# A change to a kernel

A Trainium2 kernel in Tile for eight cores. Each change is traced through the code before it is run; then its result is given, and at the end why.

## The inputs

From the reference program:

~~~python
D_MODEL = 1024
BATCH = 1
SEQ = 1024
DEPTH = 1
D_PLE = 256
CONV_WIDTH = 4
NORM_EPS = 1e-6
RG_WIDTH = D_MODEL // 2
RG_BLOCKS = 8
RG_BLOCK = RG_WIDTH // RG_BLOCKS
RG_C = 8.0
GDN_HEADS = 8
GDN_DK = 128
GDN_DV = 128
GDN_KEY = GDN_HEADS * GDN_DK
GDN_VAL = GDN_HEADS * GDN_DV
GDN_CHUNK = 64
S5_WIDTH = D_MODEL // 2
S5_GROUP = 16
S5_GROUPS = S5_WIDTH // S5_GROUP
S5_STATE = 64
D_MIX = RG_WIDTH + GDN_VAL + S5_WIDTH
N_IN = 2 * RG_WIDTH + 2 * GDN_KEY + 2 * GDN_VAL + 2 * GDN_HEADS + 2 * S5_WIDTH
kernel_name = 'hymba_style_rglru_gdn_s5_hybrid'
_first_inputs = setup_float32
_narrow_inputs = setup_float32
~~~

The reference program's inputs, by name, type and shape, before any split over the cores:

~~~text
x: bfloat16 [1, 1024, 1024]
p: bfloat16 [1, 1, 1024, 256]
norm_g: bfloat16 [1, 1024]
w_in: bfloat16 [1, 1024, 6160]
rg_conv_w: bfloat16 [1, 4, 512]
rg_conv_b: bfloat16 [1, 512]
rg_w_a: bfloat16 [1, 8, 64, 64]
rg_b_a: bfloat16 [1, 512]
rg_w_x: bfloat16 [1, 8, 64, 64]
rg_b_x: bfloat16 [1, 512]
rg_lambda: bfloat16 [1, 512]
gdn_conv_w: bfloat16 [1, 4, 3072]
gdn_a_log: bfloat16 [1, 8]
gdn_dt_bias: bfloat16 [1, 8]
gdn_norm_g: bfloat16 [1, 128]
s5_a_re: bfloat16 [1, 32, 64]
s5_a_im: bfloat16 [1, 32, 64]
s5_b_re: bfloat16 [1, 32, 64, 16]
s5_b_im: bfloat16 [1, 32, 64, 16]
s5_c_re: bfloat16 [1, 32, 16, 64]
s5_c_im: bfloat16 [1, 32, 16, 64]
s5_d: bfloat16 [1, 512]
s5_log_dt: bfloat16 [1, 32]
s5_w_glu: bfloat16 [1, 512, 512]
s5_b_glu: bfloat16 [1, 512]
w_out: bfloat16 [1, 2048, 1024]
ple_norm_g: bfloat16 [1, 1024]
ple_w_gate: bfloat16 [1, 1024, 1024]
ple_w_proj: bfloat16 [1, 256, 1024]
final_norm_g: bfloat16 [1024]
~~~

## The kernel

This version passes the check below. Parts that the changes do not touch are left out, as marked.

~~~python
import numpy as np
import concourse.bass as bass
from concourse import mybir
from concourse.kernels.custom_comms.mesh import tile_mesh_allgather_device, tile_mesh_alltoall_device
F32 = mybir.dt.float32
BF = mybir.dt.bfloat16
FH = mybir.dt.float16
ACT = mybir.ActivationFunctionType
OP = mybir.AluOpType
ALL = [list(range(8))]
CORES = ("core_a", "core_b", "hbm")
EPS = 1e-6
TWO_PI = 6.283185
def input_shard_spec():
    c = CORES
    return {
        "p": (None, None, c, None),
        "rg_conv_w": (None, None, c),
        "rg_conv_b": (None, c),
        "rg_w_a": (None, c, None, None),
        "rg_b_a": (None, c),
        "rg_w_x": (None, c, None, None),
        "rg_b_x": (None, c),
        "rg_lambda": (None, c),
        "gdn_a_log": (None, c),
        "gdn_dt_bias": (None, c),
        "s5_a_re": (None, c, None),
        "s5_a_im": (None, c, None),
        "s5_b_re": (None, c, None, None),
        "s5_b_im": (None, c, None, None),
        "s5_c_re": (None, c, None, None),
        "s5_c_im": (None, c, None, None),
        "s5_d": (None, c),
        "s5_log_dt": (None, c),
    }
def _consts():
    P = np.arange(128)
    loc = P % 64
    j64 = np.arange(64)
    cols = {}
    cols["ident"] = np.eye(128)
    cols["ctab"] = np.repeat(np.arange(128)[None], 128, 0).astype(float)
    cols["jtab"] = np.repeat(np.arange(9)[None], 128, 0).astype(float)
    sel = np.zeros((128, 256))
    for pr in range(2):
        for m in range(128):
            sel[2 * pr + m // 64, pr * 128 + m] = 1
    cols["sel"] = sel
    cols["i2"] = (loc[:, None] == j64[None, :]).astype(float)
    cols["lgt"] = (P[:, None] > P[None, :]).astype(float)
    cols["ucum"] = (P[:, None] <= P[None, :]).astype(float)
    cols["neg"] = np.where(P[:, None] <= P[None, :], 0.0, -30000.0)
    cols["ones"] = np.ones((128, 128))
    lv = []
    for b in (1, 2, 4, 8, 16, 32):
        j, i = loc[:, None], j64[None, :]
        lv.append(((i // (2 * b)) == (j // (2 * b))) & ((i // b) % 2 == 1) & ((j // b) % 2 == 0))
    cols["lev"] = np.concatenate(lv, 1).astype(float)
    E = np.zeros((128, 4, 240))
    for g in range(4):
        for c in range(16):
            E[64 + 16 * g + c, g, 112 + c] = 1
    cols["esel"] = E.reshape(128, -1)
    F = np.zeros((128, 8, 112))
    for t in range(8):
        for c in range(16):
            F[16 * t + c, t, 48 + c] = 0.5
    cols["fsel"] = F.reshape(128, -1)
    off, o, arr = {}, 0, []
    for k, v in cols.items():
        off[k] = (o, v.shape[1])
        o += v.shape[1]
        arr.append(v)
    return np.ascontiguousarray(np.concatenate(arr, 1).astype(np.float16)), off
def kernel(tc, ins, outs):
    nc = tc.nc
    V, S, G, T = nc.vector, nc.scalar, nc.gpsimd, nc.tensor
    pid = nc.partition_id()
    carr, coff = _consts()
    cdram = nc.inline_tensor(carr, name="consts")
    out = outs[0]
    with (
        tc.tile_pool(name="cst", bufs=1) as cst,
        tc.tile_pool(name="wk", bufs=2) as wk,
        tc.psum_pool(name="ps", bufs=4) as pp,
    ):
        _n = [0]
        def sb(shape, dt, name, tag=None):
            return cst.tile(shape, dt, name=name, tag=tag or name)
        def wt(shape, dt, tag, bufs=2):
            _n[0] += 1
            return wk.tile(shape, dt, name=f"{tag}_{_n[0]}", tag=tag, bufs=bufs)
        def ps(shape, tag="pa"):
            _n[0] += 1
            return pp.tile(shape, F32, name=f"ps_{_n[0]}", tag=tag, bufs={"pa": 4, "pb": 2, "pc": 2}[tag])
        with tc.block(schedule_with_timeline_sim=True):
            cc = sb([128, carr.shape[1]], FH, "cc")
            def C(name, a=0, b=None):
                o, w = coff[name]
                return cc[:, o + a : o + (w if b is None else b)]
            def bc(ap, shape):
                return ap.to_broadcast(shape)
            ident = C("ident")
            ones1 = C("ones")[0:1, :]
            x_own = sb([128, 1024], BF, "x_own")
            pA = sb([16, 128], BF, "pA")
            pG = sb([12, 128], BF, "pG")
            pS = sb([16, 128], BF, "pS")
            V.memset(pS[:], 0.0)
            ldt = sb([4, 1], BF, "ldt")
            gdp = sb([128, 2], BF, "gdp")
            bs = sb([128, 2, 2, 16], BF, "bs")
            cs = sb([16, 2, 4, 64], BF, "cs")
            wax = sb([64, 128], BF, "wax")
            gng = sb([128, 128], BF, "gng")
            fgb = sb([128, 1024], BF, "fgb")
            bgl = sb([1, 512], BF, "bgl")
            w_k = sb([128, 8, 130], BF, "w_k")
            wmx = sb([128, 512], BF, "wmx")
            V.memset(wmx[:], 0.0)
            w_sb = sb([128, 8, 512], BF, "w_sb", "w_sb")
            w_u = sb([128, 8, 128], BF, "w_u")
            w_rs = sb([128, 8, 1024], BF, "w_rs")
            w_glu = sb([128, 8, 512], BF, "w_glu")
            w_pj = sb([128, 2, 1024], BF, "w_pj")
            p_sb = sb([128, 256], BF, "p_sb")
            w_in = ins["w_in"][0].rearrange("(k p) n -> p k n", p=128)
            wo = ins["w_out"][0]
            gcw = ins["gdn_conv_w"][0]
            def w_load(eng, tile, dst, src, w):
                eng.dma_start(
                    out=tile[:, :, dst : dst + w], in_=w_in[:, :, bass.ds(pid * w + src, w)],
                    allow_slow_non_contiguous=True,
                )
            SY, AC, PL = nc.sync, nc.scalar, nc.gpsimd
            c0 = 521
            SY.dma_start(out=x_own[:], in_=ins["x"][0][bass.ds(pid * 128, 128), :])
            AC.dma_start(out=cc[:, 0:c0], in_=cdram[:, 0:c0])
            AC.dma_start(out=pA[0:8, :], in_=ins["norm_g"][0].rearrange("(k c) -> k c", c=128))
            AC.dma_start(out=pA[8:16, :], in_=ins["ple_norm_g"][0].rearrange("(k c) -> k c", c=128))
            AC.dma_start(out=ldt[:], in_=ins["s5_log_dt"][0][:, None])
            PL.dma_start(out=pS[0:2, :], in_=ins["s5_a_re"][0].rearrange("(a g) n -> a (g n)", a=2))
            PL.dma_start(out=pS[2:4, :], in_=ins["s5_a_im"][0].rearrange("(a g) n -> a (g n)", a=2))
            PL.dma_start(out=pS[11:12, 0:64], in_=ins["rg_lambda"][:, :])
            PL.dma_start(out=pS[4:8, 0:64], in_=ins["rg_conv_w"][0])
            PL.dma_start(out=pS[8:9, 0:64], in_=ins["rg_conv_b"][:, :])
            PL.dma_start(out=pS[9:10, 0:64], in_=ins["rg_b_a"][:, :])
            PL.dma_start(out=pS[10:11, 0:64], in_=ins["rg_b_x"][:, :])
            PL.dma_start(out=pS[12:16, 0:16], in_=ins["s5_d"][0].rearrange("(g c) -> g c", c=16))
            w_load(SY, w_k, 128, 5120, 1)
            w_load(SY, w_k, 129, 5128, 1)
            w_load(SY, w_k, 0, 2048, 128)
            for part in range(3):
                SY.dma_start(out=pG[4 * part : 4 * part + 4, :], in_=gcw[:, bass.ds(pid * 128 + part * 1024, 128)])
            w_load(SY, w_u, 64, 5136, 64)
            w_load(SY, w_u, 0, 0, 64)
            for i, nm in enumerate(("re", "im")):
                SY.dma_start(out=bs[:, i], in_=ins["s5_b_" + nm][0].rearrange("(a g) n c -> (g n) a c", a=2))
                SY.dma_start(out=cs[:, i], in_=ins["s5_c_" + nm][0].rearrange("g c n -> c g n"))
            SY.dma_start(out=gdp[:, 0:1], in_=ins["gdn_a_log"][0].partition_broadcast(128))
            SY.dma_start(out=gdp[:, 1:2], in_=ins["gdn_dt_bias"][0].partition_broadcast(128))
            SY.dma_start(out=cc[:, c0:], in_=cdram[:, c0:])
            SY.dma_start(out=wax[:, 0:64], in_=ins["rg_w_a"][0, 0])
            SY.dma_start(out=wax[:, 64:128], in_=ins["rg_w_x"][0, 0])
            SY.dma_start(out=gng[:], in_=ins["gdn_norm_g"][0].partition_broadcast(128))
            SY.dma_start(out=bgl[:], in_=ins["s5_b_glu"][:, :])
            expm = sb([128, 8], F32, "expm")
            V.memset(expm[:], -0.5)
            eulr = sb([128, 2], F32, "eulr")
            V.memset(eulr[:], float(np.e))
            def rsqrt(out_ap, in_ap, mul, eps, tag):
                w = in_ap.shape[1]
                t_ = wt([128, w], F32, tag)
                G.tensor_scalar(out=t_[:], in0=in_ap, scalar1=float(mul), scalar2=float(eps), op0=OP.mult, op1=OP.add)
                G.tensor_tensor(out=out_ap, in0=t_[:], in1=expm[:, 0:w], op=OP.pow)
            ssx = sb([128, 2], F32, "ssx")
            junk = sb([128, 1024], BF, "junk", "kt")
            V.scalar_tensor_tensor(out=junk[:], in0=x_own[:], scalar=1.0, in1=x_own[:], op0=OP.mult, op1=OP.mult, accum_out=ssx[:, 0:1])
            epst = sb([128, 1], F32, "epst")
            V.memset(epst[:], EPS)
            S.activation(out=ssx[:, 1:2], in_=ssx[:, 0:1], func=ACT.Sqrt, scale=1.0 / 1024, bias=epst[:])
            V.reciprocal(out=ssx[:, 1:2], in_=ssx[:, 1:2])
            dgx = sb([128, 128], BF, "dgx")
            V.tensor_scalar(out=dgx[:], in0=ident, scalar1=ssx[:, 1:2], scalar2=None, op0=OP.mult)
            pcA = sb([128, 16], F32, "pcA")
            pt = ps([128, 16])
            T.matmul(pt[:], pA[:], C("ident", 0, 16)[0:16, :], start=True, stop=True)
            V.tensor_copy(pcA[:], pt[:])
            hno = [sb([128, 4, 128], BF, f"hno{i}") for i in range(2)]
            hn = [sb([128, 8, 4, 128], BF, f"hn{i}") for i in range(2)]
            for hh in range(2):
                pt = ps([128, 4, 128])
                for k in range(4):
                    kk = hh * 4 + k
                    T.matmul(pt[:, k, :], x_own[:, kk * 128 : kk * 128 + 128], dgx[:], start=True, stop=True)
                V.tensor_tensor(out=hno[hh][:], in0=pt[:], in1=bc(pcA[:, hh * 4 : hh * 4 + 4][:, :, None], [128, 4, 128]), op=OP.mult)
                tile_mesh_allgather_device(
                    tc, hn[hh][:].rearrange("p r k t -> p r (k t)"), hno[hh][:].rearrange("p k t -> p (k t)"),
                    "R p f -> S p R f", replica_groups=ALL, stream=f"hn{hh}",
                )
            pw = ps([128, 512], "pb")
            for _ in range(4):
                T.matmul(pw[:], wmx[:, 0:128], wmx[:], start=True, stop=True)
            for _ in range(11):
                T.matmul(pw[:], hno[1][:, 0, :], hno[1][:].rearrange("p a b -> p (a b)"), start=True, stop=True)
            def gate(dst, src):
                V.tensor_copy(dst, src)
            gate(w_sb[0:1, 0, 0:512:64], hno[1][0:1, 0, 0:8])
            for dst, src, w in ((256, 512, 64), (320, 5648, 64), (128, 3072, 128), (0, 1024, 128), (384, 4096, 128)):
                w_load(SY, w_sb, dst, src, w)
            gate(p_sb[0:1, 0:1], hno[1][0:1, 0, 0:1])
            gate(w_pj[0:1, 0, 0:1], hno[1][0:1, 0, 0:1])
            gate(w_glu[64:65, 0, 0:1], hno[1][64:65, 0, 0:1])
            gate(w_rs[0:1, 0, 0:1], hno[1][0:1, 0, 0:1])
            gate(w_rs[64:65, 0, 0:1], hno[1][64:65, 0, 0:1])
            gate(fgb[0:1, 0:1], hno[1][0:1, 0, 0:1])
            SY.dma_start(out=p_sb[:], in_=ins["p"][0, 0])
            SY.dma_start(out=w_pj[:], in_=ins["ple_w_proj"][0].rearrange("(k p) n -> p k n", p=128))
            SY.dma_start(out=w_glu[64:128], in_=ins["s5_w_glu"][0].rearrange("(k p) n -> p k n", p=64))
            SY.dma_start(out=w_rs[0:64], in_=wo[0:512].rearrange("(k p) n -> p k n", p=64))
            SY.dma_start(out=w_rs[64:128], in_=wo[1536:2048].rearrange("(k p) n -> p k n", p=64))
            SY.dma_start(out=fgb[:], in_=ins["final_norm_g"][:].partition_broadcast(128))
            pcG = sb([128, 12], F32, "pcG")
            pt = ps([128, 12])
            T.matmul(pt[:], pG[:], C("ident", 0, 12)[0:12, :], start=True, stop=True)
            V.tensor_copy(pcG[:], pt[:])
            dconv = sb([128, 12, 128], BF, "dconv")
            for i in (4, 5, 6, 7, 0, 1, 2, 3, 8, 9, 10, 11):
                V.tensor_scalar(out=dconv[:, i, :], in0=ident, scalar1=pcG[:, i : i + 1], scalar2=0.5, op0=OP.mult, op1=OP.mult)
            pcS = sb([128, 16], F32, "pcS")
            pt = ps([128, 16], "pc")
            T.matmul(pt[:], pS[:], C("ident", 0, 16)[0:16, :], start=True, stop=True)
            V.tensor_copy(pcS[:], pt[:])
            lg = sb([128, 2], F32, "lg")
            pt = ps([128, 2], "pc")
            for pr in range(2):
                T.matmul(pt[:, pr : pr + 1], C("sel", pr * 128, pr * 128 + 128)[0:4, :], ldt[:], start=True, stop=True)
            dt_ = sb([128, 2], F32, "dt_")
            V.tensor_copy(lg[:], pt[:])
            G.tensor_tensor(out=dt_[:], in0=eulr[:], in1=lg[:], op=OP.pow)
            nea = sb([128, 1], F32, "nea")
            gdf = sb([128, 2], F32, "gdf")
            V.tensor_copy(gdf[:], gdp[:])
            G.tensor_tensor(out=nea[:], in0=eulr[:, 0:1], in1=gdf[:, 0:1], op=OP.pow)
            qkvT = sb([128, 3, 1027], BF, "qkvT")
            uT = sb([128, 1027], BF, "uT")
            V.memset(qkvT[:, :, 0:3], 0.0)
            V.memset(uT[:, 0:3], 0.0)
            sg2 = sb([128, 1024], BF, "sg2")
            zsb = sb([128, 8, 128], BF, "zsb")
            ab = sb([128, 8, 2], F32, "ab")
            def proj(w, c, hf, tag):
                pt = ps([128, 512], tag)
                for k in range(8):
                    T.matmul(pt[:], w[:, k, c : c + 128], hn[k // 4][:, hf * 4 : hf * 4 + 4, k % 4, :], start=(k == 0), stop=(k == 7))
                return pt
            def proj_z(t):
                pt = ps([128, 4, 128], "pb")
                for tt in range(4):
                    for k in range(8):
                        T.matmul(pt[:, tt, :], hn[k // 4][:, t + tt, k % 4, :], w_sb[:, k, 384:512], start=(k == 0), stop=(k == 7))
                S.copy(zsb[:, t : t + 4, :], pt[:])
            def proj_qkv(w, c, ct, hf, tag):
                pt = proj(w, c, hf, tag)
                dst = qkvT[:, ct, 3 + hf * 512 : 515 + hf * 512]
                if hf == 0:
                    V.tensor_copy(dst, pt[:])
                else:
                    S.copy(dst, pt[:])
            kps = [ps([128, 512]) for _ in range(2)]
            abp = ps([128, 8, 2])
            for hf in range(2):
                for k in range(4):
                    T.matmul(kps[hf][:], w_k[:, k, 0:128], hn[0][:, hf * 4 : hf * 4 + 4, k, :], start=(k == 0), stop=False)
            pw = ps([128, 512], "pb")
# ... lines 276 to 311 left out
            DT = sb([128, 8, 128], FH, "DT")
# ... lines 313 to 325 left out
            r5 = sb([128, 5, 8], F32, "r5")
            def conv(part, hf, tag="pa"):
                pt = ps([128, 4, 128], tag)
                for tt in range(4):
                    t = hf * 4 + tt
                    for j in range(4):
                        T.matmul(pt[:, tt, :], qkvT[:, part, t * 128 + j : t * 128 + j + 128], dconv[:, part * 4 + j, :], start=(j == 0), stop=(j == 3))
                th = wt([128, 4, 128], BF, "thc")
                S.activation(out=th[:], in_=pt[:], func=ACT.Tanh)
                V.scalar_tensor_tensor(out=sil[:, part, hf * 4 : hf * 4 + 4, :], in0=th[:], scalar=1.0, in1=pt[:], op0=OP.add, op1=OP.mult)
            def scale(eng, dst, part, t, col):
                if eng is S:
                    return S.activation(out=dst, in_=sil[:, part, t, :], func=ACT.Copy, scale=col[:, t : t + 1])
                eng.tensor_scalar(out=dst, in0=sil[:, part, t, :], scalar1=col[:, t : t + 1], scalar2=None, op0=OP.mult)
            def transp(i, src, hf, tag="pa"):
                pt = ps([128, 4, 128], tag)
                for tt in range(4):
                    T.matmul(pt[:, tt, :], src[:, hf * 4 + tt, :], ident, start=True, stop=True)
                dst = tT[:, i, hf * 512 : hf * 512 + 512].rearrange("p (a b) -> p a b", a=4)
                S.copy(dst, pt[:])
            NT = sb([128, 8, 128], FH, "NT")
            AqT = sb([128, 8, 128], FH, "AqT")
            TT = sb([128, 8, 64], FH, "TT")
            TM = sb([128, 8, 64], FH, "TM")
            XP = sb([128, 8, 64], FH, "XP")
            XQ = sb([128, 8, 64], FH, "XQ")
            TF = sb([128, 8, 128], FH, "TF")
# ... lines 353 to 360 left out
            for hf in range(2):
                tl = range(hf * 4, hf * 4 + 4)
                hs = slice(hf * 4, hf * 4 + 4)
                for t in tl:
                    j1 = wt([128, 128], BF, "jk")
                    if t % 2:
                        V.scalar_tensor_tensor(out=j1[:], in0=sil[:, 1, t, :], scalar=1.0, in1=sil[:, 1, t, :], op0=OP.mult, op1=OP.mult, accum_out=ssq[:, 1, t : t + 1])
                    else:
                        S.activation(out=j1[:], in_=sil[:, 1, t, :], func=ACT.Square, accum_out=ssq[:, 1, t : t + 1])
                rsqrt(rr[:, 1, hs], ssq[:, 1, hs], 1.0, EPS, "rs4")
# ... lines 371 to 402 left out
            for l in range(1, 6):
                for hf in range(2):
# ... lines 405 to 420 left out
                    if l < 5:
                        V.tensor_copy(TT[:, hs], p2[:])
                    else:
                        for r in halves:
                            V.tensor_copy(TF[r, hs, r], p2[r])
# ... lines 426 to 445 left out
            MAG = 12582912.0
            def frac(dst, src, shape, tag, bufs=2):
                r = wt(shape, F32, tag, bufs)
                V.tensor_scalar(out=r[:], in0=src, scalar1=MAG, scalar2=None, op0=OP.add)
                V.tensor_scalar(out=r[:], in0=r[:], scalar1=MAG, scalar2=None, op0=OP.subtract)
                V.tensor_tensor(out=dst, in0=src, in1=r[:], op=OP.subtract)
# ... lines 452 to 540 left out
            BT = sb([128, 4, 128], BF, "BT")
# ... lines 542 to 559 left out
            for s in range(8):
                nc.sync.dma_start(out=toep[16 * (7 - s) : 16 * (7 - s) + 16, :, 16 * s : 128], in_=krow[:, :, 0 : 128 - 16 * s])
            rgp = sb([64, 8], F32, "rgp")
            V.tensor_scalar(out=rgp[:, 4:5], in0=spx[0:64, 2, 8:9], scalar1=-4.0, scalar2=None, op0=OP.mult)
            V.tensor_scalar(out=rgp[:, 5:6], in0=spx[0:64, 2, 8:9], scalar1=4.0, scalar2=None, op0=OP.mult)
            V.tensor_scalar(out=rgp[:, 6:8], in0=pcS[0:64, 9:11], scalar1=0.5, scalar2=None, op0=OP.mult)
            for hf in range(2):
                pt = proj(w_u, 0, hf, "pb")
                (V.tensor_copy if hf == 0 else S.copy)(uT[:, 3 + hf * 512 : 515 + hf * 512], pt[:])
            for hf in range(2):
                pt = proj(w_sb, 256, hf, "pb")
# ... lines 571 to 612 left out
            U = sb([128, 4, 128], BF, "U")
# ... lines 614 to 642 left out
            t7 = sb([128, 2, 128], F32, "t7")
            t8 = sb([128, 2, 128], F32, "t8")
            V.tensor_tensor(out=t7[:], in0=wsc[:, 0], in1=cosT, op=OP.mult)
            G.tensor_tensor(out=t5[:], in0=wsc[:, 1], in1=sinT, op=OP.mult)
            V.tensor_tensor(out=xs[:, 0, :, 1:129], in0=t7[:], in1=t5[:], op=OP.subtract)
            V.tensor_tensor(out=t8[:], in0=wsc[:, 0], in1=sinT, op=OP.mult)
            G.tensor_tensor(out=t6[:], in0=wsc[:, 1], in1=cosT, op=OP.mult)
            V.tensor_tensor(out=xs[:, 1, :, 1:129], in0=t8[:], in1=t6[:], op=OP.add)
            yp = ps([128, 4, 128], "pc")
            for g in range(4):
                pr, r0 = g // 2, (g % 2) * 64
                T.matmul(yp[:, g, :], toep[:, g, :], U[:, g, :], start=True, stop=False)
                T.matmul(yp[:, g, :], clr[:, g, 1:9, :], xs[:, 0, pr, 0:128], start=False, stop=False)
                T.matmul(yp[:, g, :], ncli[:, g, 1:9, :], xs[:, 1, pr, 0:128], start=False, stop=True)
            ysb = rgB[:, 0:512].rearrange("p (a b) -> p a b", a=4)
            y3 = rgB[:, 512:1024].rearrange("p (a b) -> p a b", a=4)
            z5 = sb([128, 4, 128], BF, "z5")
            S.copy(ysb[:], yp[:])
            V.tensor_tensor(out=y3[:], in0=ysb[:], in1=ysb[:], op=OP.mult)
            V.tensor_scalar(out=y3[:], in0=y3[:], scalar1=0.044715, scalar2=1.0, op0=OP.mult, op1=OP.add)
            V.tensor_tensor(out=y3[:], in0=y3[:], in1=ysb[:], op=OP.mult)
            S.activation(out=y3[:], in_=y3[:], func=ACT.Tanh, scale=float(np.sqrt(2 / np.pi)))
            V.scalar_tensor_tensor(out=z5[:], in0=y3[:], scalar=1.0, in1=ysb[:], op0=OP.add, op1=OP.mult)
            for hh in range(2):
                pt = ps([128, 4, 128], "pc")
                for tq in range(4):
                    t = hh * 4 + tq
                    for g in range(4):
                        o = t * 112 + 48 - 16 * g
                        T.matmul(pt[64:128, tq, :], C("fsel", o, o + 64), z5[:, g, :], start=(g == 0), stop=(g == 3))
                dst = sRS[64:128, :, 0:128].rearrange("p s (c t) -> p t s c", t=8)[:, hh * 4 : hh * 4 + 4]
                S.copy(dst, pt[64:128].rearrange("p t (s c) -> p t s c", s=8))
            V.scalar_tensor_tensor(out=sRS[64:128, :, 128:256], in0=sRS[64:128, :, 0:128], scalar=0.25, in1=sg2[64:128].rearrange("p (s t) -> p s t", s=8), op0=OP.mult, op1=OP.mult)
            rRS = sb([128, 8, 256], BF, "rRS", "qkvT")
            tile_mesh_alltoall_device(tc, rRS[:], sRS[:], replica_groups=ALL, stream="rs")
            for hf in range(2):
                proj_qkv(w_sb, 128, 2, hf, "pb")
            for hf in range(2):
                proj_qkv(w_sb, 0, 0, hf, "pb")
            for hf in range(2):
                conv(2, hf, "pb")
                for t in range(hf * 4, hf * 4 + 4):
                    scale(V, wuin[:, t, 0:128], 1, t, r5[:, 3])
                    scale(S, wuin[:, t, 128:256], 2, t, sqb)
                    scale(S, kdec[:, t, :], 1, t, r5[:, 4])
            for hf in range(2):
                conv(0, hf, "pb")
            for hf in range(2):
                hs = slice(hf * 4, hf * 4 + 4)
                for t in range(hf * 4, hf * 4 + 4):
                    j1 = wt([128, 128], BF, "jq")
                    S.activation(out=j1[:], in_=sil[:, 0, t, :], func=ACT.Square, accum_out=ssq[:, 0, t : t + 1])
                rsqrt(rr[:, 0, hs], ssq[:, 0, hs], 1.0, EPS, "rs4")
                G.tensor_scalar(out=r5[:, 0, hs], in0=rr[:, 0, hs], scalar1=float(128 ** -0.5), scalar2=None, op0=OP.mult)
                G.tensor_tensor(out=r5[:, 1, hs], in0=r5[:, 0, hs], in1=eg[:, hs], op=OP.mult)
            for hf in range(2):
                hs = slice(hf * 4, hf * 4 + 4)
                for t in range(hf * 4, hf * 4 + 4):
                    scale(V, qn[:, t, :], 0, t, r5[:, 0])
                    scale(S, qe[:, t, :], 0, t, r5[:, 1])
                transp(1, qn, hf, "pb")
                pt = ps([128, 4, 128], "pb")
                for tt in range(4):
                    t = hf * 4 + tt
                    sl = slice(t * 128, t * 128 + 128)
                    T.matmul(pt[:, tt, :], tT[:, 0, sl], tT[:, 1, sl], start=True, stop=True)
                V.tensor_tensor(out=AqT[:, hs], in0=pt[:], in1=DT[:, hs], op=OP.mult)
            for t in (0, 4):
                proj_z(t)
            gz = sb([128, 8, 128], BF, "gz")
            S.activation(out=gz[:], in_=zsb[:], func=ACT.Tanh, scale=0.5)
            V.scalar_tensor_tensor(out=gz[:], in0=gz[:], scalar=1.0, in1=zsb[:], op0=OP.add, op1=OP.mult)
            G.tensor_tensor(out=gz[:], in0=gz[:], in1=bc(gng[:][:, None, :], [128, 8, 128]), op=OP.mult)
            nW = sb([128, 8, 128], FH, "nW")
            Ub = sb([128, 8, 128], BF, "Ub")
            PT = sb([128, 8, 128], FH, "PT")
            QT = sb([128, 8, 128], FH, "QT")
            for t in range(0, 8, 2):
                pt = ps([128, 2, 256])
                for tt in range(2):
                    T.matmul(pt[:, tt, :], TF[:, t + tt, :], wuin[:, t + tt, :], start=True, stop=True)
                S.mul(nW[:, t : t + 2, :], pt[:, :, 0:128], -1.0)
                V.tensor_copy(Ub[:, t : t + 2, :], pt[:, :, 128:256])
            for t in range(7):
                pt = ps([128, 128])
                T.matmul(pt[:], nW[:, t, :], kdec[:, t, :], start=True, stop=True)
                V.scalar_tensor_tensor(out=PT[:, t, :], in0=ident, scalar=egl[:, t : t + 1], in1=pt[:], op0=OP.mult, op1=OP.add)
            for hf in range(2):
                pt = ps([128, 4, 128])
                for tt in range(4):
                    t = hf * 4 + tt
                    T.matmul(pt[:, tt, :], qe[:, t, :], ident, start=True, stop=False)
                    T.matmul(pt[:, tt, :], nW[:, t, :], AqT[:, t, :], start=False, stop=True)
                S.copy(QT[:, hf * 4 : hf * 4 + 4, :], pt[:])
            w_g0 = sb([128, 5, 1024], BF, "w_g0", "nt")
            w_g1 = sb([128, 3, 1024], BF, "w_g1", "sil")
            SY.dma_start(out=w_g0[:], in_=wo[512:1152].rearrange("(k p) n -> p k n", p=128))
            SY.dma_start(out=w_g1[:], in_=wo[1152:1536].rearrange("(k p) n -> p k n", p=128))
            w_gt0 = sb([128, 4, 1024], BF, "w_gt0", "hn0")
            w_gt1 = sb([128, 4, 1024], BF, "w_gt1", "hn1")
            SY.dma_start(out=w_gt0[:], in_=ins["ple_w_gate"][0, 0:512].rearrange("(k p) n -> p k n", p=128))
            SY.dma_start(out=w_gt1[:], in_=ins["ple_w_gate"][0, 512:1024].rearrange("(k p) n -> p k n", p=128))
            sG = sb([128, 8, 128], BF, "sG")
            sso = sb([128, 8], F32, "sso")
            ro = sb([128, 8], F32, "ro")
            sts = [None]
            for t in range(7):
                sps = ps([128, 128])
                T.matmul(sps[:], kdec[:, t, :], Ub[:, t, :], start=True, stop=(t == 0))
                if t:
                    T.matmul(sps[:], PT[:, t, :], sts[t][:], start=False, stop=True)
                sn = wt([128, 128], BF, "st", 8)
                V.tensor_copy(sn[:], sps[:])
                sts.append(sn)
            for hf in range(2):
                hs = slice(hf * 4, hf * 4 + 4)
                op_ = ps([128, 4, 128])
                for tt in range(4):
                    t = hf * 4 + tt
                    T.matmul(op_[:, tt, :], AqT[:, t, :], Ub[:, t, :], start=True, stop=(t == 0))
                    if t:
                        T.matmul(op_[:, tt, :], QT[:, t, :], sts[t][:], start=False, stop=True)
                for tt in range(4):
                    t = hf * 4 + tt
                    j1 = wt([128, 128], BF, "jo")
                    S.activation(out=j1[:], in_=op_[:, tt, :], func=ACT.Square, accum_out=sso[:, t : t + 1])
                yo = wt([128, 4, 128], BF, "yo", 2)
                V.tensor_tensor(out=yo[:], in0=op_[:], in1=gz[:, hs, :], op=OP.mult)
                rsqrt(ro[:, hs], sso[:, hs], 4.0 / 128, 4 * EPS, "rso")
                pt = ps([128, 4, 128])
                for tt in range(4):
                    t = hf * 4 + tt
                    dgo = wt([128, 128], BF, "dgo", 4)
                    V.tensor_scalar(out=dgo[:], in0=ident, scalar1=ro[:, t : t + 1], scalar2=None, op0=OP.mult)
                    T.matmul(pt[:, tt, :], yo[:, tt, :], dgo[:], start=True, stop=True)
                S.copy(sG[:, hs, :], pt[:])
            rG = sb([128, 8, 128], BF, "rG", "zsb")
            tile_mesh_alltoall_device(tc, rG[:], sG[:], replica_groups=ALL, stream="g")
            gls = []
            for hh in range(2):
                pt = ps([128, 4, 128], "pc")
                for b in range(4):
                    rb = hh * 4 + b
                    T.matmul(pt[64:128, b, :], bgl[:, rb * 64 : rb * 64 + 64], ones1, start=True, stop=False)
                    for k in range(8):
                        T.matmul(pt[64:128, b, :], w_glu[64:128, k, rb * 64 : rb * 64 + 64], rRS[64:128, k, 0:128], start=False, stop=(k == 7))
                gls.append(pt)
            for hh in range(2):
                th = wt([128, 4, 128], BF, "th5")
                S.activation(out=th[64:128], in_=gls[hh][64:128], func=ACT.Tanh, scale=0.5)
                V.scalar_tensor_tensor(out=rRS[64:128, hh * 4 : hh * 4 + 4, 0:128], in0=th[64:128], scalar=1.0, in1=rRS[64:128, hh * 4 : hh * 4 + 4, 128:256], op0=OP.add, op1=OP.mult)
            h1 = sb([128, 1024], F32, "h1", "wuin")[:]
            tlt = sb([128, 3, 1024], F32, "tlt", "rg3")
            h2, th2 = tlt[:, 0, :], tlt[:, 1, :]
            hb = sb([128, 1024], BF, "hb", "qe")
            st2 = sb([128, 8], F32, "st2")
            hps = [ps([128, 512], "pb") for _ in range(2)]
            for src, wf, first in ((rRS, lambda k: w_rs[:, k], True), (rG, lambda k: w_g0[:, k] if k < 5 else w_g1[:, k - 5], False)):
                for hh in range(2):
                    for k in range(8):
                        T.matmul(hps[hh][:], src[:, k, 0:128], wf(k)[:, hh * 512 : hh * 512 + 512], start=(first and k == 0), stop=(not first and k == 7))
            hT = sb([128, 8, 128], BF, "hT", "qn")
            for hh in range(2):
                sl = slice(hh * 512, hh * 512 + 512)
                V.tensor_tensor(out=h1[:, sl], in0=hps[hh][:], in1=x_own[:, sl], op=OP.add)
                S.copy(hb[:, sl], h1[:, sl])
                pt = ps([128, 4, 128])
                for k in range(4):
                    kk = hh * 4 + k
                    T.matmul(pt[:, k, :], hb[:, kk * 128 : kk * 128 + 128], ident, start=True, stop=True)
                if hh == 0:
                    V.tensor_tensor(out=hT[:, 0:4], in0=pt[:], in1=bc(pcA[:, 8:12][:, :, None], [128, 4, 128]), op=OP.mult)
                else:
                    V.tensor_tensor(out=hT[:, 4:8], in0=pt[:], in1=bc(pcA[:, 12:16][:, :, None], [128, 4, 128]), op=OP.mult)
            for hh in range(2):
                sl = slice(hh * 512, hh * 512 + 512)
                jk = wt([128, 512], BF, "thg")
                S.activation(out=jk[:], in_=h1[:, sl], func=ACT.Square, accum_out=st2[:, hh : hh + 1])
            V.tensor_tensor(out=st2[:, 2:3], in0=st2[:, 0:1], in1=st2[:, 1:2], op=OP.add)
            rsqrt(st2[:, 3:4], st2[:, 2:3], 4.0 / 1024, 4 * EPS, "rsh")
            gps = [ps([128, 512]) for _ in range(2)]
            for hh in range(2):
                for k in range(8):
                    T.matmul(gps[hh][:], hT[:, k, :], (w_gt0, w_gt1)[k // 4][:, k % 4, hh * 512 : hh * 512 + 512], start=(k == 0), stop=(k == 7))
            for hh in range(2):
                sl = slice(hh * 512, hh * 512 + 512)
                th = th2[:, sl]
                S.activation(out=th, in_=gps[hh][:], func=ACT.Tanh, scale=st2[:, 3:4])
                V.scalar_tensor_tensor(out=th, in0=th, scalar=1.0, in1=pj[:, sl], op0=OP.add, op1=OP.mult)
                V.tensor_tensor(out=h2[:, sl], in0=th, in1=h1[:, sl], op=OP.add)
                jk = wt([128, 512], BF, "thg")
                S.activation(out=jk[:], in_=h2[:, sl], func=ACT.Square, accum_out=st2[:, 4 + hh : 5 + hh])
            V.tensor_tensor(out=st2[:, 6:7], in0=st2[:, 4:5], in1=st2[:, 5:6], op=OP.add)
            rsqrt(st2[:, 7:8], st2[:, 6:7], 1.0 / 1024, EPS, "rsh")
            for hh in range(2):
                sl = slice(hh * 512, hh * 512 + 512)
                V.tensor_tensor(out=h2[:, sl], in0=h2[:, sl], in1=fgb[:, sl], op=OP.mult)
            ob = sb([128, 1024], BF, "ob", "kt")
            V.tensor_scalar(out=ob[:, 0:512], in0=h2[:, 0:512], scalar1=st2[:, 7:8], scalar2=None, op0=OP.mult)
            S.activation(out=ob[:, 512:1024], in_=h2[:, 512:1024], func=ACT.Copy, scale=st2[:, 7:8])
            every = sb([128, 8, 1024], BF, "every", "w_rs")
            tile_mesh_allgather_device(tc, every[:], ob[:], "R p f -> S p R f", replica_groups=ALL)
            nc.sync.dma_start(out=out[0].rearrange("(r p) f -> p r f", p=128), in_=every[:])
~~~

## The check

Each version is built for the chip and then run in the instruction-level simulator with its race detector on. The run must end, and the outputs must be finite and agree with the reference within bounds. A version can fail by a data race, a semaphore race, a deadlock, NaN or inf, wrong values, a read of memory that it has not written, or a refusal by the build. The simulator fills memory that was never written with NaN and refuses most reads of bytes that still belong to an earlier tile. Tile gives a tile its slot at its first write; tiles of one tag take their slots in the order in which the code first writes them, while other ready work may be reordered; a deadlock over slots is found when the kernel is built.

## Change 1, to the kernel above

~~~diff
--- before.py
+++ after.py
@@ -1,6 +1,7 @@
 import numpy as np
 import concourse.bass as bass
 from concourse import mybir
+from concourse.libnrt import PhysicalAddress, get_dma_mask_from_physical, physical_to_logical_core_id
 from concourse.kernels.custom_comms.mesh import tile_mesh_allgather_device, tile_mesh_alltoall_device
 F32 = mybir.dt.float32
 BF = mybir.dt.bfloat16
@@ -72,6 +73,8 @@
         o += v.shape[1]
         arr.append(v)
     return np.ascontiguousarray(np.concatenate(arr, 1).astype(np.float16)), off
+def _phys_table(node):
+    return {physical_to_logical_core_id(k, node): k for k in range(128)}
 def kernel(tc, ins, outs):
     nc = tc.nc
     V, S, G, T = nc.vector, nc.scalar, nc.gpsimd, nc.tensor
@@ -840,6 +843,22 @@
             ob = sb([128, 1024], BF, "ob", "kt")
             V.tensor_scalar(out=ob[:, 0:512], in0=h2[:, 0:512], scalar1=st2[:, 7:8], scalar2=None, op0=OP.mult)
             S.activation(out=ob[:, 512:1024], in_=h2[:, 512:1024], func=ACT.Copy, scale=st2[:, 7:8])
-            every = sb([128, 8, 1024], BF, "every", "w_rs")
-            tile_mesh_allgather_device(tc, every[:], ob[:], "R p f -> S p R f", replica_groups=ALL)
-            nc.sync.dma_start(out=out[0].rearrange("(r p) f -> p r f", p=128), in_=every[:])
+        every = sb([128, 8, 1024], BF, "every", "w_rs")
+        with tc.collective(replica_groups=ALL, shared_outs=[every[:]], sems=1, stream="o") as c2:
+            (recv,) = c2.sems
+            for arm in tc.SwitchCoreId([mybir.EngineType.Pool, mybir.EngineType.SP]):
+                rank = arm.logical % 8
+                phys = _phys_table(arm.node_id_4)
+                peers = [phys[arm.logical - rank + r] for r in range(8)]
+                if rank:
+                    root = PhysicalAddress.from_phys(peers[0], node_id=arm.node_id_4)
+                    c2.remote_dma(
+                        every[:, rank, :], ob[:], remote_sem=recv, pid=root.pnc, routing_id=root.rid,
+                        dma_engine_mask=get_dma_mask_from_physical(arm.pa.phys, peers[0]),
+                    )
+                else:
+                    nc.sync.dma_start(out=out[0][0:128, :], in_=ob[:])
+                    c2.wait_entry_barrier(synchronizes=[every[:]])
+                    got = sum(bin(get_dma_mask_from_physical(q, arm.pa.phys)).count("1") for q in peers[1:])
+                    c2.wait_inc(recv, got, acquire=[every[:]])
+                    nc.sync.dma_start(out=out[0][128:1024, :].rearrange("(r p) f -> p r f", p=128), in_=every[:, 1:8, :])
~~~

### Trace

1. The diff, hunk by hunk.
- Hunk 1 imports `PhysicalAddress`, `get_dma_mask_from_physical` and `physical_to_logical_core_id`.
- Hunk 2 adds `_phys_table(node)`, a Python dictionary from logical to physical id over `range(128)`.
- Hunk 3 removes the final all-gather and the full-output store. In their place, outside `tc.block`, it opens a collective on stream "o" with one semaphore `recv`, whose shared output is `every` (tag "w_rs", [128, 8, 1024] BF). Seven cores send `ob` into `every[:, rank, :]`. Rank 0 stores rows 0 to 127 from `ob` and rows 128 to 1023 from `every[:, 1:8, :]`.

2. Names and build-time values. `_phys_table` is defined at module level before `kernel`, and its names come from the new import. 16 chips of 8 cores give 128 ids, so `range(128)` covers one node. For logical 0, `rank` is 0 and `peers` is phys[0..7]. For logical 3, `rank` is 3 and `arm.logical - rank` is 0, so the same eight peers result. For logical 7 the list is again phys[0..7]. For logical 11 it would be phys[8..15]. All members of a group therefore name one list and one root, `peers[0]`.

3. Dedent. `every` is now created after the `tc.block` body closes, but still inside the `with` that opens `cst`, `wk` and `pp`. Are the tiles still alive? `ob` belongs to `cst`, whose context encloses the new lines, so its bytes stay valid.

4. Slot of `every`. Tag "w_rs" has bufs=1, and its earlier tile is `w_rs`, [128, 8, 1024] BF, 16384 bytes per partition. `every` has the same shape, so there is no growth. The last readers of `w_rs` are the `hps` matmuls in the `rRS` pass. They feed `h1`, then `h2`, then `ob`, so they lie upstream of everything sent. The slot can be released with no cycle: no later reader of `w_rs` is printed.

5. Could a remote write land in the root's slot while the root's TensorE still reads `w_rs`? A fast sender, say rank 5, may finish `ob` before rank 0 has run its `hps` matmuls. Rank 5's arm holds only `c2.remote_dma(...)` and no `wait_entry_barrier`. The collective declares `shared_outs=[every[:]]`, which names the buffer whose readiness peers must learn. The root issues no remote write, and it calls `c2.wait_entry_barrier(synchronizes=[every[:]])` explicitly. That reads as a core that sends nothing having to consume a barrier which a sender consumes within its own send. The body of `remote_dma` is not printed and the Trainium skill does not say. No printed line shows an unordered write, so no finding rests here.

6. Count on `recv`. A sender q uses `get_dma_mask_from_physical(arm.pa.phys, peers[0])`, with itself as source and the root as destination. The root sums the set bits of `get_dma_mask_from_physical(q, arm.pa.phys)` for q in `peers[1:]`, with the arguments in the same order. Rank 1's term is the mask from phys[1] to phys[0], the very mask rank 1 passes; rank 4's and rank 7's match likewise. The skill's DMA engines page says that each participating engine's last descriptor posts a strongly ordered +1 after that engine's data. If the mask selects the participating engines, seven sends post exactly the sum. Seven engines' worth or seven times sixteen, both sides compute it alike.

7. Can the one wait be met by the wrong increments? The same DMA page warns that an intermediate value does not say which bytes have landed, and that DMAs sharing a semaphore can fill each other's count. Here seven DMAs share `recv`, but the only wait is for the total of all seven. A missing +1 from rank 2 cannot be replaced, since rank 6 posts no more than its own share. Only the full sum satisfies `wait_inc(recv, got, acquire=[every[:]])`. The collective has its own stream "o" and one semaphore, and nothing else increments it in printed code.

8. Reads on the root. `every[:, 0, :]` is never written on rank 0. The store takes `every[:, 1:8, :]`: first trip r=1, written by rank 1; middle trip r=4, by rank 4; last trip r=7, by rank 7. Slot 0 is not read. The `acquire` names `every`, so the store that follows depends on the wait. Source [128, 7, 1024] matches destination rows 128 to 1023, 896 = 7 × 128, rearranged to p, r, f. Row r·128+p meets partition p, the order in which `x_own` took `pid * 128`.

9. The first store. `out[0][0:128, :]` takes `ob`, [128, 1024], with matching shape and dtype. `ob` is written by `V.tensor_scalar` on columns 0:512 and `S.activation` on 512:1024, and Tile's tracking orders the DMA after both. The two stores touch disjoint rows, so their order does not matter.

10. Deadlock. The root waits for its entry barrier and then for the seven sends. Senders need their own `ob` and the root's readiness. All eight enter the same collective. The two engines in `SwitchCoreId`, Pool and SP, cover the issuer of `nc.sync.dma_start`; the engine issuing the remote send is not printed. No ring of waits appears in printed lines.

11. Output of the other seven cores. Before, each core ran `nc.sync.dma_start(out=out[0]...)` over all 1024 rows. Now the `if rank:` arm writes nothing to `out`. If every core's `out` is compared, ranks 1 to 7 hold never-written memory, which is NaN. If the output is taken from the first core, the result is whole. `input_shard_spec` describes inputs only, and no printed line says which copy is compared. Eight unsynchronised full stores into one shared DRAM tensor would race in the passing version, so `out` looks private to each core. The open question is only whose copy counts.

12. Remote writes against crossbar transposes: the hang page warns of the two in flight together. No DMA in the printed lines transposes; transposes here are matmuls against `ident`. Closed.

13. Weighing. The gather is consistent in ranks, masks, counts, shapes and rows. The riskiest new access is the remote write into the root's "w_rs" slot, for which `shared_outs=[every[:]]` with the entry barrier is the closing line. The one substantial doubt is step 11: NaN would surface if the seven unwritten copies are checked. No printed line demands that, so a pass is narrowly the likelier forecast, with NaN in an output as the first failure otherwise.

Verdict before the run: it passes the check (chance of passing: 60 in 100).

### Result

The version passed the check.

## Why change 1 passed

A near version read memory that it had not written, or went out of bounds:

~~~text
concourse.bass_interp.WorkerFailure: Worker process crashed during simulation: 2 (exit code 1), 3 (exit code 1), 4 (exit code 1), 5 (exit code 1), 6 (exit code 1), 7 (exit code 1), 8 (exit code 1)
Worker 2 raised RuntimeError: Attempt to read data for sbuf tensor every_1957 (id: 217) accessed memory that's potentially conflicting with
- w_rs_130 (line 92, id: 23)
(The other workers' errors are in this exception's `raised`, and on stderr.)
~~~

From that version to this one:

~~~diff
--- before.py
+++ after.py
@@ -847,5 +847,5 @@
         with tc.collective(replica_groups=ALL, shared_outs=[every[:]], sems=1, stream="o") as c2:
             (recv,) = c2.sems
-            for arm in tc.SwitchCoreId([mybir.EngineType.Pool]):
+            for arm in tc.SwitchCoreId([mybir.EngineType.Pool, mybir.EngineType.SP]):
                 rank = arm.logical % 8
                 phys = _phys_table(arm.node_id_4)
@@ -858,7 +858,7 @@
                     )
                 else:
+                    nc.sync.dma_start(out=out[0][0:128, :], in_=ob[:])
                     c2.wait_entry_barrier(synchronizes=[every[:]])
                     got = sum(bin(get_dma_mask_from_physical(q, arm.pa.phys)).count("1") for q in peers[1:])
                     c2.wait_inc(recv, got, acquire=[every[:]])
-        nc.sync.dma_start(out=out[0][0:128, :], in_=ob[:])
-        nc.sync.dma_start(out=out[0][128:1024, :].rearrange("(r p) f -> p r f", p=128), in_=every[:, 1:8, :])
+                    nc.sync.dma_start(out=out[0][128:1024, :].rearrange("(r p) f -> p r f", p=128), in_=every[:, 1:8, :])
~~~

On ranks 1 to 7 nothing in the printed code fills `every`: each core's send goes to the root's copy, so the local slot still holds `w_rs`, which has the same tag. The easiest break is therefore any read of `every` outside rank 0.

The near version had both `nc.sync.dma_start` stores after the arms, so every core executed `in_=every[:, 1:8, :]`. Seven workers, 2 to 8, crashed, and worker 2's message names `every_1957` conflicting with `w_rs_130`. Worker 1, likely the root, is not listed. Waiting could not have helped: a dependent after the join waits for the largest count over the arms, but a padded count brings the other cores no data.

In this version the store stands in the `else:` arm, after `c2.wait_inc(recv, got, acquire=[every[:]])`, and the switch now also names `mybir.EngineType.SP`, the engine that issues the stores. By default `wait_inc` itself holds no engine; the later read of `every` waits for this arm's `got`. Sender and root call the mask function with the same (sender, root) arguments, so the counts agree. The store skips slot 0, which nobody sends. The deciding rule, that bytes of an earlier tile may not be read, comes from the message and the stated check.

On a chip. No chip run of this version is shown, and a pass in the simulator leaves that open.

The trace in hindsight. The forecast was right. Step 8 decided it, with the sums of step 6: only the root reads `every`, and only slots 1 to 7.

Step 10 is loose in "The root waits for its entry barrier and then for the seven sends": `wait_inc` holds no engine by default; the store from `every` waits for `got`, and so does the end of the kernel.

Step 5 closed on a guess about the unseen send. Step 6 rested on an "if" about the mask, and step 11 guessed that `out` is private. The pass settles for the checker that the counts meet, that the root's slot is not overwritten early, and that seven cores leaving `out` unwritten is accepted. The trace did not say outright that a read of `every` on another rank would meet `w_rs`.

To carry over. When a symmetric gather becomes sends to one root, check that every read of the receive buffer stands in the root's arm after its `acquire`: on the other cores the buffer is never filled, and a wait after the join does not fill it.
